# A change to a kernel

A Trainium2 kernel in Tile. Each change is traced through the code before it is run; then its result is given, and at the end why.

## The inputs

From the reference program:

~~~python
D_MODEL = 1024
BATCH = 1
SEQ = 256
DEPTH = 2
N_A_LAYERS = DEPTH // 2
N_B_LAYERS = DEPTH - N_A_LAYERS
A_CHUNK = 128
A_GROUPS = 8
A_WIDTH = 2 * D_MODEL
A_GROUP_DIM = A_WIDTH // A_GROUPS
B_HEADS = 16
B_HEAD_DIM = D_MODEL // B_HEADS
B_BLOCK = 256
B_TOPK = 3
B_QCHUNK = 32
N_EXPERTS = 64
TOP_K = 8
N_GROUPS = 8
TOPK_GROUPS = 4
EXPERT_DIM = 256
SHARED_DIM = 256
ROUTED_SCALE = 2.5
MOE_ROW_BLOCK = 128
RMS_EPS = 1e-6
LN_EPS = 1e-5
NEG_INF = -1e30
DEPTH_2 = 4
N_MIXERS = 3
BLOCK = 128
ROPE_THETA = 10000.0
NORM_EPS = 1e-6
A_HEADS = 8
A_HEAD_DIM = D_MODEL // (2 * A_HEADS)
A_V_DIM = 2 * A_HEAD_DIM
A_IN = 4 * A_HEADS * A_HEAD_DIM + A_HEADS * A_V_DIM
B_HEAD_DIM_2 = D_MODEL // B_HEADS
B_IN = 3 * B_HEADS * B_HEAD_DIM_2
C_HEADS = 16
C_KV_HEADS = 2
C_GROUP = C_HEADS // C_KV_HEADS
C_HEAD_DIM = 64
WINDOW = 128
C_IN = (C_HEADS + 2 * C_KV_HEADS) * C_HEAD_DIM
ROPE_DIM = 64
FFN_HIDDEN = -(-8 * D_MODEL // (3 * 256)) * 256
N_A = (DEPTH_2 + 2) // 3
def setup_inputs(seed=0):
    out = dict(first_inputs(seed))
    for name, value in second_inputs(seed + 1).items():
        if name != "x":
            out[name + "_2"] = value
    return out
def setup_inputs(seed=0):
    import zlib
    import numpy as np
    out = dict(_drawn_inputs(seed))
    spreads = {}
    factors = {'norm_mix': 6.261,
     'a_b_in': 4.754,
     'a_ln_g': 8.0,
     'a_ln_b': 8.0,
     'a_b_s': 5.034,
     'kv_norm': 8.0,
     'kv_ada_b': 2.694,
     'c_sinks_2': 4.524,
     'norm_ffn': 5.451,
     'moe_bias': 4.111}
    for name, (base, spread) in spreads.items():
        noise = np.random.default_rng([zlib.crc32(name.encode()), seed]).standard_normal(out[name].shape)
        drawn = base * np.exp(spread * noise) if base else spread * noise
        out[name] = __import__('jax').numpy.asarray(drawn.astype(out[name].dtype))
    for name, factor in factors.items():
        out[name] = (out[name] * factor).astype(out[name].dtype)
    return out
~~~

## The kernel

This version passes the check below. Parts that the changes do not touch are left out, as marked.

~~~python
import math
from contextlib import ExitStack, nullcontext
import concourse.bass as bass
import concourse.tile as tile
from concourse import mybir
from numpy import float32 as np_f32
F32 = mybir.dt.float32
F32R = mybir.dt.float32r
BF16 = mybir.dt.bfloat16
I32 = mybir.dt.int32
AF = mybir.ActivationFunctionType
OP = mybir.AluOpType
AX = mybir.AxisListType
D = 1024
S = 256
NE = 64
RMS_EPS = 1e-6
LN_EPS = 1e-5
NEG = -1e30
RINGN = 3
ORDER = [('k', 0, 0), ('q', 0, 0), ('v', 0, 1), ('k', 1, 2), ('q', 1, 2), ('v', 1, 2)]
MORDER = [('k', 0, 0), ('q', 0, 0), ('v', 0, 1), ('k', 1, 2), ('q', 1, 2), ('v', 1, 2)]
WSTEPS = 2
R2 = 7
GMLP_TAGS = dict(z8=2, wT=1, uu=2, h4=4, ob=16, kx=4, gr=1, n2=5, j=1, a1=2, ar=1, hw=3, lw=3)
MOBA_TAGS = dict(rn=2, qz=2, h4=8, ob=8, kx=2, v=2, gr=1, n2=4, ro=2, sm=2, pt=4, j=1, a1=4, ar=1, hw=3, lw=3)
TAGS2 = dict(rn=4, rp=2, qz=2, h4=4, ob=8, kx=2, v=2, gr=1, n2=3, ro=2, sm=2, pt=3, j=1, a1=4, hw=4, lw=4)
MOE_TAGS = dict(a8=1, xg=2, x8=2, kx=4, gr=1, n2=4, a1=6, r2=R2, vv=3, ar=1, j=1)
BANKS1 = dict(A=3, B=2, C=2, E=1)
BANKS2 = dict(A=4, B=2, C=2)
BANKSX = dict(G=2, X=2, C=1, Y=2, E=1)
DENSE = 2
CLASSES = [(128, 10), (64, 20), (32, 32)]
OFFSETS = {128: 0.3, 64: 0.5, 32: 0.9}
MANY = 54
CAPS = [S] * DENSE + [c for c, n in CLASSES for _ in range(n)]
def place_order():
    out = [((r + 0.5) / DENSE, 0, ("full", r)) for r in range(DENSE)]
    r = DENSE
    for c, n in CLASSES:
        m = 128 // c
        out += [((j + OFFSETS[c]) * m / n, m, ("part", r + j, n // m, c)) for j in range(n // m)]
        r += n
    return [x for _, _, x in sorted(out)]
class Net:
    def __init__(self, ctx, tc, ins, out, taps=None, upto=None):
        self.tc, self.nc, self.i, self.out = tc, tc.nc, ins, out
        self.upto = upto
        e = ctx.enter_context
        self.cst = e(tc.tile_pool(name="cst", bufs=1))
        self.ring = e(tc.tile_pool(name="ring", bufs=RINGN))
        self.sm = e(tc.tile_pool(name="sm", bufs=34))
        self.colp = e(tc.tile_pool(name="colp", bufs=14))
        self.stack = ExitStack()
        ctx.callback(self.stack.close)
    def phase(self, tags, banks, first=(), small=False):
        self.stack.close()
        self.ps = self.stack.enter_context(self.tc.tile_pool(name="ps", bufs=1, space=bass.MemoryType.PSUM,
                                                             reuse_waits="tile"))
        self.banks = banks
        self.pa = self.stack.enter_context(self.tc.tile_pool(name="pa", bufs=1, reuse_waits="tile")) if first else None
        self.first = first
        self.pp = self.stack.enter_context(self.tc.tile_pool(name="pp", bufs=1, reuse_waits="tile"))
        self.rp = self.stack.enter_context(self.tc.tile_pool(name="rp", bufs=1, reuse_waits="tile")) if small else None
        self.tags = tags
        self.nload = 0
    def T(self, tag, shape, dt=F32):
        pool = self.pa if tag in self.first else self.pp
        return pool.tile([128] + list(shape), dt, name=tag, tag=tag, bufs=self.tags[tag])
    def ts(self, n, p=128, dt=F32):
        return self.sm.tile([p, n], dt, name="sm", tag="sm", padded_shape=[128, 8])
    def col(self):
        return self.colp.tile([128, 8], F32, name="col", tag="col")
    def pw(self, tag, shape=(512,)):
        return self.ps.tile([128] + list(shape), F32, name=tag, tag=tag, bufs=self.banks[tag])
    def consts(self):
        nc, c = self.nc, self.cst
        it = self.T("a1", [128], I32)
        nc.gpsimd.iota(it, pattern=[[1, 128]], base=0, channel_multiplier=-1)
        self.ident = c.tile([128, 128], F32, name="ident")
        nc.vector.tensor_scalar(self.ident, it, 0.0, None, op0=OP.is_equal)
        self.gt = c.tile([128, 128], F32, name="gt")
        nc.vector.tensor_scalar(self.gt, it, 0.0, None, op0=OP.is_gt)
        self.le = c.tile([128, 128], F32, name="le")
        nc.vector.tensor_scalar(self.le, it, 0.0, None, op0=OP.is_le)
        self.ones = c.tile([128, 128], F32, name="ones")
        nc.vector.memset(self.ones, 1.0)
        self.sel = c.tile([128, 128], F32, name="sel")
        nc.vector.memset(self.sel, 0.0)
        for g in range(4):
            nc.vector.memset(self.sel[32 * g:32 * g + 1, :], 1.0)
        self.io = c.tile([128, S], F32, name="io")
        nc.gpsimd.iota(self.io, pattern=[[1, S]], base=0, channel_multiplier=0,
                       allow_small_or_imprecise_dtypes=True)
        self.pio = c.tile([128, 2], F32, name="pio")
        nc.gpsimd.iota(self.pio, pattern=[[128, 2]], base=0, channel_multiplier=1,
                       allow_small_or_imprecise_dtypes=True)
        self.mhalf = c.tile([128, 2], F32, name="mhalf")
        nc.vector.memset(self.mhalf, -0.5)
    def load(self, srcs, shape, cond=None):
        srcs = srcs if isinstance(srcs, list) else [srcs]
        r = self.tags.get("r2", 0)
        n = RINGN + r
        self.nload += 1
        if (self.nload * r) // n > (self.nload - 1) * r // n:
            t = self.T("r2", shape)
        else:
            t = self.ring.tile([128] + list(shape), F32, name="w", tag="w")
        if cond is not None:
            self.nc.gpsimd.memset(t, 0.0)
        for j, src in enumerate(srcs):
            self.nc.sync.dma_start(t if len(srcs) == 1 else t[:, j], src, cond=cond)
        return t
    def parts(self, f, h, l):
        self.nc.scalar.copy(h, f)
        self.nc.vector.tensor_sub(l, f, h.bitcast(F32))
    def split(self, w):
        h = self.T("hw", list(w.shape[1:]), F32R)
        l = self.T("lw", list(w.shape[1:]), F32R)
        n = w.shape[1] // min(4, w.shape[1])
        for a in range(0, w.shape[1], n):
            self.parts(w[:, a:a + n], h[:, a:a + n], l[:, a:a + n])
        return h, l
    def colload(self, src):
        t = self.col()
        self.nc.gpsimd.dma_start(t, src.rearrange("(p k) -> p k", k=8))
        return t
    def bc(self, src, n):
        return bass.AP(tensor=src.tensor, offset=src.offset, ap=[[0, 128], [1, n]])
    def row(self, tag, src, n):
        t = self.T(tag, [n])
        self.nc.gpsimd.dma_start(t, self.bc(src, n))
        return t
    def rstd(self, srcs, n, eps):
        nc = self.nc
        if len(srcs) == 1:
            srcs = [srcs[0][:, 0:n // 2], srcs[0][:, n // 2:n]]
        ss = self.ts(len(srcs))
        for j, s in enumerate(srcs):
            junk = self.T("j", [s.shape[1]], BF16)
            nc.scalar.activation(junk, s, AF.Square, scale=1.0 / math.sqrt(n), accum_out=ss[:, j:j + 1])
        r, a = self.ts(1), self.ts(1)
        nc.vector.tensor_scalar(a, ss[:, 0:1], ss[:, 1:2], eps, op0=OP.add, op1=OP.add)
        nc.gpsimd.tensor_tensor(r, a, self.mhalf[:, 0:1], op=OP.pow)
        return r
    def norm_row(self, x, r=None):
        r = r or self.rstd([x], D, RMS_EPS)
        xn = self.T("kx", [D])
        self.nc.vector.tensor_scalar(xn, x, r, None, op0=OP.mult)
        return xn
    def rows_to(self, xn, mods, f):
        nc = self.nc
        ps = [self.pw("C", (4, 128)), self.pw("C" if self.banks["C"] > 1 else "G", (4, 128))]
        for k in (0, 2, 4, 6, 1, 3, 5, 7):
            nc.tensor.transpose(ps[k % 2][:, k // 2], xn[:, bass.ds(k, 128, step=8)], self.ident)
        for n, (g, sh) in enumerate(mods):
            for odd in range(2):
                ks = bass.ds(odd, 4, step=2)
                o = f(n, ks)
                for j in range(4):
                    k = slice(2 * j + odd, 2 * j + odd + 1)
                    if odd:
                        nc.vector.tensor_scalar(o[:, j], ps[1][:, j], g[:, k], sh[:, k], op0=OP.mult, op1=OP.add)
                    else:
                        nc.scalar.activation(o[:, j], ps[0][:, j], AF.Identity, scale=g[:, k], bias=sh[:, k])
                yield n, ks, o
    def to_T(self, xn, *mods):
        h = [(self.T("h4", [8, 128], F32R), self.T("h4", [8, 128], F32R)) for _ in mods]
        for n, ks, f in self.rows_to(xn, mods, lambda n, ks: self.T("n2", [4, 128])):
            self.parts(f, h[n][0][:, ks], h[n][1][:, ks])
        return h
    def to_T_scaled(self, x, g):
        nc = self.nc
        h, l = self.T("h4", [8, 128], F32R), self.T("h4", [8, 128], F32R)
        ps = [self.pw("C", (4, 128)) for _ in range(2)]
        for k in (0, 2, 4, 6, 1, 3, 5, 7):
            nc.tensor.transpose(ps[k % 2][:, k // 2], x[:, bass.ds(k, 128, step=8)], self.ident)
        for k in range(8):
            p = ps[k % 2][:, k // 2]
            nc.scalar.activation(h[:, k], p, AF.Copy, scale=g[:, k:k + 1])
            nc.vector.scalar_tensor_tensor(l[:, k], p, g[:, k:k + 1], h[:, k].bitcast(F32),
                                           op0=OP.mult, op1=OP.subtract)
        return h, l
    def scales(self, t, r, rope):
        rn = self.T("rn", [2])
        self.nc.vector.tensor_scalar(rn[:, 0:1], r, 0.125, None, op0=OP.mult)
        self.nc.vector.tensor_copy(rn[:, 1:2], r)
        self.rn[t] = rn
        if rope:
            self.rp[t] = self.T("rp", [2, 2, 64])
            self.nc.vector.tensor_scalar(self.rp[t], self.rope[:, :, t], rn[:, 1:2], None, op0=OP.mult)
    def to_full(self, xn, g, sh):
        hf = self.T("a8", [8, S])
        for t in range(2):
            for _ in self.rows_to(xn[t], [(g, sh)], lambda n, ks: hf[:, ks, 128 * t:128 * t + 128]):
                pass
        return hf
    def mm3(self, out, wa, xa, start, stop):
        nc = self.nc
        nc.tensor.matmul(out, wa[0], xa[0], start=start, stop=False)
        nc.tensor.matmul(out, wa[0], xa[1], start=False, stop=False)
        nc.tensor.matmul(out, wa[1], xa[0], start=False, stop=stop)
    def units_of(self, w, c0, n):
        wv = w.rearrange("(p k) n -> p k n", k=8)
        kn = 2048 // n
        return [self.load(wv[:, kn * j:kn * j + kn, c0:c0 + n], [kn, n]) for j in range(8 // kn)]
    def proj_rows(self, h, units, n, tag="A"):
        ws = [self.split(u) for u in units]
        kn = 8 // len(units)
        ps = [self.pw(tag), self.pw(tag)]
        for t in range(2):
            for k in range(8):
                hw, lw = ws[k // kn]
                if len(hw.shape) == 4:
                    wk = hw[:, :, k % kn, :], lw[:, :, k % kn, :]
                    o = ps[t][:, 0:n].rearrange("p (a b) -> p a b", a=2)
                else:
                    wk = hw[:, k % kn, :], lw[:, k % kn, :]
                    o = ps[t][:, 0:n]
                self.mm3(o, (h[t][0][:, k], h[t][1][:, k]), wk, k == 0, k == 7)
        return ps
    def out_unit(self, w, u):
        return self.load(w.rearrange("(m p) n -> p m n", p=128)[:, 2 * u:2 * u + 2], [2, D])
    def acc_units(self, accs, items, first, last, hold=None):
# ... lines 225 to 227 left out
        for t in range(2):
            tk = slice(t * 128, t * 128 + 128)
            for n, (a, w) in enumerate(items):
                end = last and n == len(items) - 1
                with self.tc.issue_after(ins) if t and n == hold else nullcontext():
                    mh = [(m, half) for m in range(2) for half in range(2)]
                    for m, half in sorted(mh, key=lambda x: x[::-1]) if end else mh:
                        st = first and n == 0 and m == 0
                        sp = end and m == 1
                        for (x, y, s0, s1) in ((0, 0, st, False), (0, 1, False, False), (1, 0, False, sp)):
                            ins = nc.tensor.matmul(accs[t][half], a[m][x][:, tk],
                                                   w[y][:, m, half * 512:half * 512 + 512], start=s0, stop=s1).ins
    def accs(self):
        return [[self.pw("A"), self.pw("A")], [self.pw("A"), self.pw("E" if "E" in self.banks else "A")]]
    def ada_init(self):
        nc = self.nc
# ... lines 244 to 247 left out
        self.brow = self.cst.tile([128, D], F32, name="brow")
# ... lines 249 to 251 left out
        self.eb = self.cst.tile([128, 2, NE], F32, name="eb")
        for li in range(2):
            nc.scalar.dma_start(self.eb[:, li], self.bc(self.i["moe_bias"][li], NE))
        self.crep = self.cst.tile([128, 8, 32], F32, name="crep")
        nc.vector.tensor_copy(self.crep, sc[:, :, None].to_broadcast([128, 8, 32]))
    def ada_steps(self, w, b, n, kind, res, place=0):
        nc = self.nc
        st = {}
        def unit(half, j):
            if half == 0 and j == 0:
                if kind == "col":
                    st["b"] = self.colload(b[n * D:(n + 1) * D])
                    res["v"] = self.col()
                else:
                    res["v"] = self.T("gr", [D])
            c0 = n * D + half * 512
            t = self.load(w.rearrange("(p k) n -> p k n", k=8)[:, 4 * j:4 * j + 4, c0:c0 + 512], [4, 512])
# ... lines 269 to 271 left out
                nc.tensor.matmul(st["ps"][32 * g:32 * g + 32], self.crep[:, 4 * j + g], t[:, g],
                                 start=j == 0, stop=j == 1)
            if j == 0:
                return
            row = self.T("ar", [512])
            nc.scalar.copy(row, st["ps"])
            q = self.pw("E")
            if kind == "col":
# ... lines 280 to 283 left out
                nc.vector.tensor_add(res["v"][hp], q[hp, 0:8], st["b"][hp])
            else:
                cs = slice(half * 512, half * 512 + 512)
                one = slice(32 * place, 32 * place + 1)
# ... lines 288 to 291 left out
    def gain(self, g, sc):
        r = self.col()
        self.nc.vector.scalar_tensor_tensor(r, sc, 1.0, g, op0=OP.add, op1=OP.mult)
        return r
    def mix_weights(self):
        nc, i = self.nc, self.i
        self.wT = self.T("wT", [8, 128])
        self.bs = self.cst.tile([128, 8], F32, name="bs")
        ws = self.T("kx", [8, 128])
        br = self.T("a1", [128])
        nc.gpsimd.dma_start(ws, i["a_w_s"][0].rearrange("g t s -> t g s"))
        nc.gpsimd.dma_start(br[0:8], i["a_b_s"][0])
# ... lines 304 to 314 left out
    def gmlp(self, h, fill):
# ... lines 316 to 318 left out
        st = self.sm.tile([128, 2, 4, 6], F32, name="bst", tag="bst", bufs=1)
        for q in range(4):
            bv = self.row("n2", i["a_b_in"][0, 2048 + 512 * q:], 512)
            ps = self.proj_rows(h, self.units_of(win, 2048 + 512 * q, 512), 512)
            cs = slice(512 * q, 512 * q + 512)
# ... lines 324 to 329 left out
        for t in range(2):
# ... lines 331 to 335 left out
            nc.vector.tensor_scalar(nm, mv[:, 0:1], r, -1.0, op0=OP.mult, op1=OP.mult)
            sc.append((r, nm))
        y = []
        for q in range(4):
            cs = slice(512 * q, 512 * q + 512)
            lg = self.row("n2", i["a_ln_g"][0, 512 * q:], 512)
            lb = self.row("n2", i["a_ln_b"][0, 512 * q:], 512)
            bu = self.row("n2", i["a_b_in"][0, 512 * q:], 512)
            for t in range(2):
                nc.scalar.activation(z[t][:, cs], z[t][:, cs], AF.Identity, scale=sc[t][0], bias=sc[t][1])
# ... lines 346 to 376 left out
    def add_gated(self, accs, g, t):
        nc = self.nc
        for half in range(2):
            cs = slice(512 * half, 512 * half + 512)
            y = self.T("n2", [512])
            nc.vector.tensor_mul(y, accs[t][half], g[:, cs])
            nc.vector.tensor_add(self.x[t][:, cs], self.x[t][:, cs], y)
    def swiglu_full(self, hf, wg, wu, wd, out):
        nc = self.nc
        a = self.T("n2", [2, S])
        for m in range(2):
            ps = self.pw("G", (2, S))
            ms = slice(128 * m, 128 * m + 128)
            for q, w in enumerate((wg, wu)):
                for k in range(8):
                    nc.tensor.matmul(ps[:, q], w[:, k, ms], hf[:, k], start=k == 0, stop=k == 7)
            nc.scalar.activation(a[:, m], ps[:, 0], AF.Silu)
            nc.vector.tensor_mul(a[:, m], a[:, m], ps[:, 1])
        for t in range(2):
            for half in range(2):
                cs = slice(512 * half, 512 * half + 512)
                ps = self.pw("Y")
                for m in range(2):
                    nc.tensor.matmul(ps, a[:, m, 128 * t:128 * t + 128], wd[:, m, cs], start=m == 0, stop=m == 1)
                out(t, cs, ps)
    def route(self, hf, li):
        nc, i = self.nc, self.i
        rp = self.rp
        rt = {}
        wr = self.T("n2", [8, NE])
        nc.gpsimd.dma_start(wr, i["moe_router"][li].rearrange("(p k) e -> p k e", k=8))
        eb = self.eb[:, li]
        ps = self.pw("X", (8, NE))
        for t in range(2):
            for k in range(8):
                nc.tensor.matmul(ps[:, t], hf[:, k, t * 128:t * 128 + 128], wr[:, k], start=k == 0, stop=k == 7)
        sc = rp.tile([128, 2, NE], F32, name="sc", tag="sc")
        nc.scalar.activation(sc, ps[:, 0:2], AF.Sigmoid)
        ch = rp.tile([128, 2, NE], F32, name="ch", tag="ch")
        nc.vector.tensor_add(ch, sc, eb[:, None, :].to_broadcast([128, 2, NE]))
        m8 = rp.tile([128, 16, 8], F32, name="m8", tag="m8")
# ... lines 418 to 420 left out
        gs = rp.tile([128, 2, 8], F32, name="gs", tag="gs")
        nc.vector.tensor_add(gs.rearrange("p t g -> p (t g)"), m8[:, :, 0], m8[:, :, 1])
        gk = rp.tile([128, 2, 8], F32, name="gk", tag="gk")
        c1 = rp.tile([128, 2, 8, 8], F32, name="c1", tag="c1")
        c2 = rp.tile([128, 2, 8, 8], F32, name="c2", tag="c2")
# ... lines 426 to 433 left out
        pen = rp.tile([128, 2, 8], F32, name="pen", tag="pen")
# ... lines 435 to 438 left out
        msk = rp.tile([128, 2, NE], F32, name="msk", tag="msk")
        for t in range(2):
            t8 = rp.tile([128, 8], F32, name="t8", tag="t8")
# ... lines 442 to 449 left out
        kr = rp.tile([NE, NE], F32, name="kr", tag="kr")
        nc.vector.scalar_tensor_tensor(kr, pc[0:NE, 0], 64.0, self.io[0:NE, 0:NE], op0=OP.mult, op1=OP.subtract)
        cc = rp.tile([NE, 1], F32, name="cc", tag="cc")
        nc.vector.tensor_copy(cc, pc[0:NE, 1, 0:1])
        kc = rp.tile([NE, 1], F32, name="kc", tag="kc")
        nc.vector.tensor_scalar(kc, cc, 64.0, self.pio[0:NE, 0:1], op0=OP.mult, op1=OP.subtract)
        cmp = rp.tile([NE, NE], F32, name="cmp", tag="cmp")
        rk = rp.tile([NE, 1], F32, name="rk", tag="rk")
        nc.vector.tensor_scalar(cmp, kr, kc, 0.0, op0=OP.is_gt, op1=OP.add, accum_out=rk)
        pm = rp.tile([NE, NE], F32, name="pm", tag="pm")
# ... lines 460 to 463 left out
        ids = rp.tile([1, 2, NE], I32, name="ids", tag="ids")
        rt["chosen"] = nc.vector.tensor_copy(ids, pi[0:1, 0:2]).ins
        rt["ids"] = ids
        wt = rp.tile([128, 2, NE], F32, name="wt", tag="wt")
# ... lines 468 to 473 left out
        mr = rp.tile([128, 2, NE], F32, name="mr", tag="mr")
        wk = rp.tile([128, 2, NE], F32, name="wk", tag="wk")
        pt = self.pw("X", (4, 128))
        for j, src in enumerate((msk, wt)):
            for t in range(2):
                nc.tensor.transpose(pt[0:NE, 2 * j + t], src[:, t], self.ident)
        tT = self.T("n2", [4, 128])[0:NE]
        nc.scalar.copy(tT, pt[0:NE])
        pr = self.pw("X", (8, NE))
# ... lines 483 to 487 left out
        pp = self.pw("X", (8, NE))
# ... lines 489 to 491 left out
        pos = rp.tile([128, 2, NE], F32, name="pos", tag="pos")
# ... lines 493 to 495 left out
        rr = rp.tile([128, 2, NE, 4], F32R, name="rr", tag="rr")
# ... lines 497 to 502 left out
        wo = rp.tile([128, 2, NE], F32, name="wo", tag="wo")
# ... lines 504 to 510 left out
        fl = rp.tile([NE, 2], F32, name="fl", tag="fl")
        nc.vector.tensor_tensor(fl[:, 0:1], po[0:NE, 0, 0:1], self.capc, op=OP.is_gt)
        idc = rp.tile([NE, 1], F32, name="idc", tag="idc")
# ... lines 514 to 517 left out
        q = rp.tile([NE, NE], F32, name="q", tag="q")
# ... lines 519 to 521 left out
        nov = rp.tile([1, 2], I32, name="nov", tag="nov")
# ... lines 523 to 526 left out
        oid = rp.tile([1, 2, NE], I32, name="oid", tag="oid")
# ... lines 528 to 530 left out
    def expert_w(self, li, e, some=None):
        i = self.i
        def one(w, kk):
            src = w[li, bass.ds(e, 1)]
            return src.rearrange("o (p k) n -> p (o k) n", k=8) if kk == 8 else \
                src.rearrange("o (m p) n -> p (o m) n", p=128)
        return (lambda: self.load(one(i["moe_w_gate"], 8), [8, 256], some),
                lambda: self.load(one(i["moe_w_up"], 8), [8, 256], some),
                lambda: self.load(one(i["moe_w_down"], 2), [2, 1024], some))
    def rank_w(self, li, r):
        ids = self.rt["ids"]
        e = self.nc.sync.value_load(ids[0:1, 0, r:r + 1], min_val=0, max_val=NE - 1)
        if r < MANY:
            return self.expert_w(li, e)
        n = self.nc.sync.value_load(ids[0:1, 1, r:r + 1], min_val=0, max_val=S)
        return self.expert_w(li, e, n > 0)
    def add_weighted(self, gate, wcol=None):
        nc = self.nc
        def out(t, cs, ps):
            v = self.T("vv", [512])
            if wcol:
                nc.vector.scalar_tensor_tensor(v, ps, wcol(t), gate["v"][:, cs], op0=OP.mult, op1=OP.mult)
            else:
                nc.vector.tensor_mul(v, ps, gate["v"][:, cs])
            nc.vector.tensor_add(self.x[t][:, cs], self.x[t][:, cs], v)
        return out
    def gather(self, groups, xh, xl, gm, sh):
        nc, rt = self.nc, self.rt
        n = len(groups) * 128
        P = self.T("n2", [2, S], F32R)
        for b, (rs, cap) in enumerate(groups):
            m = 128 // cap
            for t in range(2):
                nc.vector.tensor_tensor(
                    P[:, t, 128 * b:128 * b + 128].rearrange("p (m c) -> p m c", m=m),
                    self.io[:, None, 0:cap].to_broadcast([128, m, cap]),
                    rt["pos"][:, t, rs, None].to_broadcast([128, m, cap]), op=OP.is_equal)
        xg = self.T("xg", [8, S])
        for k in range(0, 8, 2):
            ps = self.pw("X", (2, S))
            for kk in range(2):
                for t in range(2):
                    for q, x in enumerate((xh, xl)):
                        nc.tensor.matmul(ps[:, kk, 0:n], x[:, t, bass.ds(k + kk, 128, step=8)], P[:, t, 0:n],
                                         start=t == 0 and q == 0, stop=t == 1 and q == 1)
                nc.scalar.activation(xg[:, k + kk, 0:n], ps[:, kk, 0:n], AF.Identity,
                                     scale=gm[:, k + kk:k + kk + 1], bias=sh[:, k + kk:k + kk + 1])
        return P, xg
    def group(self, li, b, r0, step, cap, P, xg, gate):
        nc, rt = self.nc, self.rt
        m = 128 // cap
        s0 = 128 * b
        w = [self.rank_w(li, r0 + step * j) for j in range(m)]
        wg = [f[0]() for f in w]
        wu = [f[1]() for f in w]
        wd = [f[2]() for f in w]
        pa = self.pw("C")
        for t in range(2):
            nc.tensor.matmul(pa[:, 0:4 * m].rearrange("p (r c) -> p r c", c=4), P[:, t, s0:s0 + 128],
                             rt["rr"][:, t, bass.ds(r0, m, step=step)], start=t == 0, stop=t == 1)
        tw = self.ts(4)
        for j in range(m):
            js = slice(j * cap, j * cap + cap)
            nc.vector.tensor_copy(tw[js, 0:3], pa[js, 4 * j:4 * j + 3])
        nc.vector.tensor_scalar(tw[:, 0:1], tw[:, 0:1], -1.0, None, op0=OP.add)
        nc.vector.tensor_add(tw[:, 3:4], tw[:, 1:2], tw[:, 2:3])
        pt = self.T("a1", [S], F32R)
        nc.vector.tensor_scalar(pt, self.io, tw[:, 0:1], None, op0=OP.is_equal)
        gu = self.pw("G", (2, 256))
        for q, ww in enumerate((wg, wu)):
            for k in range(8):
                for j in range(m):
                    nc.tensor.matmul(gu[j * cap:j * cap + cap, q],
                                     xg[:, k, s0 + j * cap:s0 + j * cap + cap], ww[j][:, k],
                                     start=k == 0, stop=k == 7)
        a = self.T("a1", [256])
        nc.scalar.activation(a, gu[:, 0], AF.Silu)
        nc.vector.tensor_mul(a, a, gu[:, 1])
        pT = self.pw("C", (4, 128))
        for f in range(2):
            nc.tensor.transpose(pT[:, f], a[:, 128 * f:128 * f + 128], self.ident)
        aT = self.T("a1", [2, 128])
        nc.vector.tensor_copy(aT, pT[:, 0:2])
        yh, yl = self.T("kx", [1024], F32R), self.T("kx", [1024], F32R)
        for half in range(2):
            cs = slice(512 * half, 512 * half + 512)
            py = self.pw("Y")
            for f in range(2):
                for j in range(m):
                    js = slice(j * cap, j * cap + cap)
                    nc.tensor.matmul(py[js], aT[:, f, js], wd[j][:, f, cs], start=f == 0, stop=f == 1)
            v = self.T("vv", [512])
            nc.vector.scalar_tensor_tensor(v, py, tw[:, 3:4], gate["v"][:, cs], op0=OP.mult, op1=OP.mult)
            self.parts(v, yh[:, cs], yl[:, cs])
        for t in range(2):
            for half in range(2):
                cs = slice(512 * half, 512 * half + 512)
                ps = self.pw("Y")
                tk = slice(t * 128, t * 128 + 128)
                nc.tensor.matmul(ps, pt[:, tk], yh[:, cs], start=True, stop=False)
                nc.tensor.matmul(ps, pt[:, tk], yl[:, cs], start=False, stop=True)
                nc.vector.tensor_add(self.x[t][:, cs], self.x[t][:, cs], ps)
    def moe_consts(self):
        nc, c = self.nc, self.cst
        self.low8 = c.tile([128, 8, 8], F32, name="low8")
        nc.vector.memset(self.low8, 1.0)
        nc.gpsimd.affine_select(self.low8, self.low8, pattern=[[1, 8], [-1, 8]], compare_op=OP.is_gt, fill=0.0,
                                base=0, channel_multiplier=0)
        self.caps = c.tile([128, NE], F32, name="caps")
        j = 0
        while j < NE:
            n = j
            while n < NE and CAPS[n] == CAPS[j]:
                n += 1
            nc.vector.memset(self.caps[:, j:n], float(CAPS[j]))
# ... lines 646 to 648 left out
        self.capc = c.tile([NE, 1], F32, name="capc")
        nc.vector.tensor_copy(self.capc, p[0:NE, 0, 0:1])
    def moe(self, li, xn, g, sh, gate, gates, early=(), late=()):
        nc, i = self.nc, self.i
        with self.tc.high_priority(offset=500):
            hf = self.to_full(xn, g, sh)
            self.rt = rt = self.route(hf, li)
        xh, xl = self.T("x8", [2, D], F32R), self.T("x8", [2, D], F32R)
        with self.tc.issue_after(rt["chosen"]):
            for t in range(2):
                self.parts(xn[t], xh[:, t], xl[:, t])
        early = list(early)
        for f in gates + early[0:4]:
            f()
        self.swiglu_full(hf, self.load(i["sh_w_gate"][li].rearrange("(p k) n -> p k n", k=8), [8, 256]),
                         self.load(i["sh_w_up"][li].rearrange("(p k) n -> p k n", k=8), [8, 256]),
                         self.load(i["sh_w_down"][li].rearrange("(m p) n -> p m n", p=128), [2, D]),
                         self.add_weighted(gate))
        for f in early[4:]:
            f()
        order = place_order()
        part = [(bass.ds(x[1], 128 // x[3], step=x[2]), x[3]) for x in order if x[0] == "part"]
        late = list(late)
        nl = len(late)
        done = 0
        for n, x in enumerate(order):
            if x[0] == "full":
                r = x[1]
                w = [f() for f in self.rank_w(li, r)]
                self.swiglu_full(hf, *w, self.add_weighted(gate, lambda t, r=r: rt["w"][:, t, r:r + 1]))
            else:
                if done % 2 == 0:
                    P, xg = self.gather(part[done:done + 2], xh, xl, g, sh)
                self.group(li, done % 2, *x[1:], P, xg, gate)
                done += 1
            while late and (nl - len(late)) * len(order) < (n + 1) * nl:
                late.pop(0)()
        self.overflow(li, hf, gate)
    def overflow(self, li, hf, gate):
        nc, tc, rt = self.nc, self.tc, self.rt
        n = nc.values_load(rt["nov"][0:1, 0:1], min_val=0, max_val=NE)
        with tc.For_i(0, n, 1) as j:
            e = nc.sync.value_load(rt["oid"][0:1, 0, bass.ds(j, 1)], min_val=0, max_val=NE - 1)
            r = nc.vector.value_load(rt["oid"][0:1, 1, bass.ds(j, 1)], min_val=0, max_val=NE - 1)
            wc = self.ts(2)
            nc.vector.tensor_copy(wc, rt["wo"][:, :, bass.ds(r, 1)].rearrange("p t o -> p (t o)"))
            w = [f() for f in self.expert_w(li, e)]
            self.swiglu_full(hf, *w, self.add_weighted(gate, lambda t: wc[:, t:t + 1]))
    def attn_consts(self):
        nc, c = self.nc, self.cst
        self.ib = c.tile([128, 128], BF16, name="ib")
        nc.vector.tensor_copy(self.ib, self.ident)
        self.mc = c.tile([128, 128], BF16, name="mc")
        nc.vector.memset(self.mc, 0.0)
        nc.gpsimd.affine_select(self.mc, self.mc, pattern=[[-1, 128]], compare_op=OP.is_ge, fill=NEG,
                                base=0, channel_multiplier=1)
        self.mw = c.tile([128, 128], BF16, name="mw")
        nc.vector.memset(self.mw, 0.0)
        nc.gpsimd.affine_select(self.mw, self.mw, pattern=[[1, 128]], compare_op=OP.is_gt, fill=NEG,
                                base=0, channel_multiplier=-1)
        z = c.tile([128, 3, 128], F32, name="mstk")
        nc.vector.memset(z, -1.0)
        for b in (0, 2):
            nc.gpsimd.affine_select(z[:, b], z[:, b], pattern=[[1, 128]], compare_op=OP.is_gt, fill=0.0,
                                    base=0, channel_multiplier=-1)
        self.mstk = z
    def attn_tiles(self):
        self.rn, self.rp = [None, None], [None, None]
        self.qz = [self.T("qz", [2, 4, S]) for _ in range(2)]
        for a in range(2):
            for qz in self.qz:
                for b in range(2):
                    self.nc.gpsimd.memset(qz[64 * a:64 * a + 64, 1 - a, 2 * b:2 * b + 2], 0.0)
    def second_consts(self):
# ... lines 723 to 726 left out
        for inst, layer in ((0, 0), (1, 3)):
# ... lines 728 to 735 left out
            lam = c.tile([128, 1], F32, name=f"lam{inst}")
            nc.vector.tensor_sub(lam, s[:, 1:2], s[:, 0:1])
            nc.vector.tensor_scalar(lam, lam, -li, None, op0=OP.add)
            sg = c.tile([128, 1], F32, name=f"sg{inst}")
            nc.gpsimd.dma_start(sg, i["a_subln_2"][inst].rearrange("(p o) -> p o", o=1))
            nc.vector.tensor_scalar(sg, sg, 1.0 - li, None, op0=OP.mult)
            self.lam.append(lam)
            self.sg.append(sg)
        self.sk = c.tile([128, 16], F32, name="sinks")
        nc.gpsimd.dma_start(self.sk, self.bc(i["c_sinks_2"][0], 16))
    def rope_tables(self):
        nc, c = self.nc, self.cst
        pi = c.tile([128, 2], I32, name="posi")
        nc.gpsimd.dma_start(pi, self.i["positions_2"][0].rearrange("(t p) -> p t", p=128))
        pf = c.tile([128, 2], F32, name="posf")
# ... lines 751 to 760 left out
        for off, add in ((0.25, math.pi / 2), (0.0, 0.0)):
# ... lines 762 to 771 left out
            nc.scalar.activation(f, r, AF.Sin)
            out.append(f)
        cos, sin = out
        self.rope = c.tile([128, 2, 2, 2, 64], F32, name="rope")
        for s, f in enumerate((0.125, 1.0)):
            for h in range(2):
                cs = slice(32 * h, 32 * h + 32)
                nc.vector.tensor_scalar(self.rope[:, s, :, 0, cs], cos, f, None, op0=OP.mult)
                nc.vector.tensor_scalar(self.rope[:, s, :, 1, cs], sin, f if h else -f, None, op0=OP.mult)
    def do_rope(self, ps, n, s, t, out):
        nc = self.nc
        a = ps.rearrange("p (h d) -> p h d", d=64)
        b, e = self.T("n2", [n, 64]), self.T("n2", [n, 64])
        nc.vector.tensor_tensor(b, a, self.rp[t][:, s, 0, None, :].to_broadcast([128, n, 64]), op=OP.mult)
        for h in range(2):
            o, q = slice(32 * h, 32 * h + 32), slice(32 - 32 * h, 64 - 32 * h)
            nc.vector.tensor_tensor(e[:, :, o], a[:, :, q],
                                    self.rp[t][:, s, 1, None, o].to_broadcast([128, n, 32]), op=OP.mult)
        nc.vector.tensor_tensor(out.rearrange("p (h d) -> p h d", d=64), b, e, op=OP.add)
    def rows_T(self, rows, nb):
        ps = self.pw("C", (4, 128))
        for b in range(nb):
            self.nc.tensor.transpose(ps[:, b], rows[:, 128 * b:128 * b + 128], self.ident)
        return ps[:, 0:nb]
    def rows(self, ps, t, rope, s):
        r = self.T("ro", [512])
        if rope:
            self.do_rope(ps[t], 8, s, t, r)
        else:
            self.nc.scalar.activation(r, ps[t], AF.Copy, scale=self.rn[t][:, s:s + 1])
        return self.rows_T(r, 4)
    def k_T(self, ps, rope):
        k = self.T("kx", [4, S])
        for t in range(2):
            self.nc.scalar.copy(k[:, :, 128 * t:128 * t + 128], self.rows(ps, t, rope, 1))
        return k
    def q_T(self, ps, rope, g):
        nc = self.nc
        for t in range(2):
            p = self.rows(ps, t, rope, 0)
            for a in range(2):
                hs = slice(64 * a, 64 * a + 64)
                eng = nc.scalar.copy if a else nc.vector.tensor_copy
                eng(self.qz[g][hs, a, :, 128 * t:128 * t + 128], p[hs])
    def softmax(self, c, kT, win, sm, sink=None):
        nc = self.nc
        pss = []
        for a in range(2):
# ... lines 820 to 827 left out
            nc.tensor.matmul(ps[:, 2], self.ib, self.mc, start=False, stop=True, skip_group_check=True)
            pss.append(ps)
        mx = self.ts(6)
        m3 = mx.rearrange("p (a b) -> p a b", b=3)
        for a in range(2):
            nc.vector.tensor_reduce(m3[:, a], pss[a][:, 0:3], axis=AX.X, op=OP.max)
        nm = self.ts(4)
        n2 = nm.rearrange("p (a b) -> p a b", b=2)
        nc.vector.tensor_tensor(m3[:, :, 1], m3[:, :, 1], m3[:, :, 2], op=OP.max)
        if sink is not None:
            nc.vector.tensor_tensor(m3[:, :, 0:2], m3[:, :, 0:2], sink[:, :, None].to_broadcast([128, 2, 2]), op=OP.max)
        nc.vector.tensor_scalar(n2, m3[:, :, 0:2], -1.0, None, op0=OP.mult)
        su = self.ts(4)
        for a in range(2):
            nc.scalar.activation(sm[:, a, 0], pss[a][:, 0], AF.Exp, bias=nm[:, 2 * a:2 * a + 1],
                                 accum_out=su[:, 2 * a:2 * a + 1])
            nc.scalar.activation(sm[:, a, 1:3], pss[a][:, 1:3], AF.Exp, bias=nm[:, 2 * a + 1:2 * a + 2],
                                 accum_out=su[:, 2 * a + 1:2 * a + 2])
        if sink is not None:
            es = self.ts(4)
            nc.vector.tensor_tensor(es.rearrange("p (a b) -> p a b", b=2), n2,
                                    sink[:, :, None].to_broadcast([128, 2, 2]), op=OP.add)
            nc.scalar.activation(es, es, AF.Exp)
            nc.vector.tensor_add(su, su, es)
        return su
    def pT(self, p):
        nc = self.nc
        ps = self.pw("C", (4, 128))
        for b in range(3):
            nc.tensor.transpose(ps[:, b], p[:, b], self.ident)
        o = self.T("pt", [3, 128])
        nc.scalar.copy(o, ps[:, 0:3])
        return o
    def pv_pair(self, pts, vs):
        nc = self.nc
        o = self.pw("C")[:, 0:S]
        for a in range(2):
            nc.tensor.matmul(o[64 * a:64 * a + 64], vs(a, 0), pts[a][:, 0:2].rearrange("p b q -> p (b q)"),
                             start=True, stop=False)
        for a in range(2):
            nc.tensor.matmul(o[64 * a:64 * a + 64, 128:256], vs(a, 1), pts[a][:, 2], start=False, stop=True)
        return o
# ... lines 870 to 882 left out
    def stick_pair(self, c, kT, vs, out):
        nc = self.nc
        st, pts = [], []
        for a in range(2):
# ... lines 887 to 900 left out
            nc.vector.tensor_mul(l, l, self.mstk)
            st.append((ps, fl, z, l))
        yield
        for ps, fl, z, l in st:
# ... lines 905 to 910 left out
            for b in (0, 2):
                nc.gpsimd.affine_select(p[:, b], p[:, b], pattern=[[1, 128]], compare_op=OP.is_gt, fill=0.0,
                                        base=0, channel_multiplier=-1)
            pts.append(p)
        yield c // 4
        self.parts(self.pv_pair(pts, vs), *out)
    def diff_head(self, c, kT, v, lam, sg, out):
# ... lines 918 to 932 left out
        ss, a, r = self.ts(2), self.ts(2), self.ts(2)
        on = self.T("a1", [2, 128])
        for t in range(2):
            nc.scalar.activation(on[:, t], o[:, t], AF.Square, scale=rs[:, t:t + 1], accum_out=ss[:, t:t + 1])
# ... lines 937 to 945 left out
    def stages(self, n, ready=2):
        for _ in range(n):
            if self.coming:
                self.under.append([self.coming.pop(0)(), None])
            for e in list(self.under):
                if e[1] is not None and e[1] >= ready:
                    continue
                with self.tc.high_priority(offset=500):
                    e[1] = next(e[0], self)
                if e[1] is self:
                    self.under.remove(e)
    def attend(self, wq, q0, hq, wk, k0, hk, wv, v0, hv, wo, rope, core, order=ORDER, fill=lambda: None):
# ... lines 958 to 963 left out
        for what, g, steps in order:
            c0 = 512 * g
            if what == "k":
                ps = self.proj_rows(hk, self.units_of(wk, k0 + c0, 512), 512)
                self.stages(steps, ready)
                kT[g] = self.k_T(ps, rope)
            elif what == "q":
                ps = self.proj_rows(hq, self.units_of(wq, q0 + c0, 512), 512)
                self.stages(steps, ready)
                self.q_T(ps, rope, g)
                self.coming += [lambda c=c, g=g, n=4 * g + c: core(
                    n, kT[g][:, c], v[g][:, :, 128 * c:128 * c + 128], self.of_chunk(o, n)) for c in range(4)]
            else:
                ps = self.proj_rows(hv, self.units_of(wv, v0 + c0, 512), 512)
                self.stages(steps, ready)
# ... lines 979 to 981 left out
            fill()
        while self.under or self.coming:
            self.stages(1)
        return self.attn_out(o, wo)
    @staticmethod
    def of_chunk(o, n):
        return o[n // 2][0][:, n % 2], o[n // 2][1][:, n % 2]
    def attn_out(self, o, wo):
        accs = self.accs()
        it = [(tuple(self.of_chunk(o, 2 * u + m) for m in range(2)), self.out_unit(wo, u)) for u in range(4)]
        self.acc_units(accs, it, True, True, max(4 - self.tags["hw"], 0))
        return accs
    @staticmethod
    def of_pair(v):
        return lambda a, t: v[:, t, 64 * a:64 * a + 64]
    def moba(self, hk, hq, fill):
        i = self.i
        return self.attend(i["b_w_q"][0], 0, hq, i["kv_w_k"], 0, hk, i["kv_w_v"], 0, hk, i["b_w_o"][0], False,
                           lambda c, k, v, o: self.softmax_pair(c, k, self.of_pair(v), False, o), MORDER, fill)
    def stick(self, h):
        w = self.i["b_w_in_2"][0]
        with self.tc.issue_after(self.silu):
            self.tables = self.nc.scalar.preload_act_table_set("natural_log_exp_and_others").ins
        return self.attend(w, 0, h, w, 1024, h, w, 2048, h, self.i["b_w_out_2"][0], False,
                           lambda c, k, v, o: self.stick_pair(c, k, self.of_pair(v), o))
    def diff(self, h, inst):
        i = self.i
        w = i["a_w_in_2"][inst]
        return self.attend(w, 0, h, w, 1024, h, w, 2048, h, i["a_w_out_2"][inst], True,
                           lambda c, k, v, o: self.diff_head(c, k, v, self.lam[inst], self.sg[inst], o))
    def window(self, h):
# ... lines 1013 to 1015 left out
        ps = self.proj_rows(h, self.units_of(w, 1024, 256), 256)
        v, kT = self.T("v", [2, 128]), self.T("kx", [2, S])
        for t in range(2):
            nc.scalar.activation(v[:, t], ps[t][:, 128:256], AF.Copy, scale=self.rn[t][:, 1:2])
            r, d = self.T("a1", [128]), self.T("a1", [2, 2, 64])
            self.do_rope(ps[t][:, 0:128], 2, 1, t, r)
            nc.vector.tensor_copy(d, r.rearrange("p (h d) -> p h d", d=64)[:, :, None].to_broadcast([128, 2, 2, 64]))
            nc.scalar.copy(kT[:, :, 128 * t:128 * t + 128], self.rows_T(d.rearrange("p h e d -> p (h e d)"), 2))
        self.under, self.coming = [], []
        for g in range(2):
            self.q_T(self.proj_rows(h, self.units_of(w, 512 * g, 512), 512), True, g)
            self.coming += [lambda g=g, n=4 * g + c: self.softmax_pair(
                n, kT[:, g], lambda a, t: v[:, t, 64 * g:64 * g + 64], True, self.of_chunk(o, n),
                self.sk[:, 2 * n:2 * n + 2])
                for c in range(4)]
            self.stages(WSTEPS if g == 0 else 4)
        while self.under or self.coming:
            self.stages(1)
        return self.attn_out(o, i["c_w_out_2"][0])
    def ffn(self, h, li):
        nc, i = self.nc, self.i
        nu = i["ffn_w_gate_2"].shape[2] // 256
        wg = i["ffn_w_gate_2"][li].rearrange("(p k) n -> p k n", k=8)
        wu = i["ffn_w_up_2"][li].rearrange("(p k) n -> p k n", k=8)
        accs, pend = None, []
        for u in range(nu):
            cs = slice(256 * u, 256 * u + 256)
            un = [self.load([wg[:, 4 * j:4 * j + 4, cs], wu[:, 4 * j:4 * j + 4, cs]], [2, 4, 256]) for j in range(2)]
            ps = self.proj_rows(h, un, 512, "B" if u else "A")
            acts = []
            for t in range(2):
                s = self.T("a1", [256])
                self.silu = nc.scalar.activation(s, ps[t][:, 0:256], AF.Silu, scale=self.rn[t][:, 1:2]).ins
                nc.vector.scalar_tensor_tensor(s, ps[t][:, 256:512], self.rn[t][:, 1:2], s, op0=OP.mult, op1=OP.mult)
                acts.append(s)
            if u == 1:
                accs = self.accs()
            if pend and u < nu - 2:
                self.acc_units(accs, [pend.pop(0)], u == 1, False)
            ah, al = self.T("ob", [2, S], F32R), self.T("ob", [2, S], F32R)
            pt = self.pw("C", (2, 2, 128))
            for t in range(2):
# ... lines 1058 to 1060 left out
                self.parts(pt[:, t], ah[:, :, tk], al[:, :, tk])
            pend.append((tuple((ah[:, m], al[:, m]) for m in range(2)), self.out_unit(i["ffn_w_down_2"][li], u)))
        self.acc_units(accs, pend, False, True, 0)
        return accs
    def add_normed(self, accs, g, t):
        nc = self.nc
        ys = []
        for half in range(2):
            y = self.T("n2", [512])
            nc.vector.tensor_mul(y, accs[t][half], g[:, 512 * half:512 * half + 512])
            ys.append(y)
        r = self.rstd(accs[t], D, RMS_EPS)
        for half in range(2):
            xs = self.x[t][:, 512 * half:512 * half + 512]
            nc.vector.scalar_tensor_tensor(xs, ys[half], r, xs, op0=OP.mult, op1=OP.add)
    def second(self, h):
        ng = self.i["norm_gains_2"]
        for li in range(4):
# ... lines 1079 to 1108 left out
    def store(self):
        for t in range(2):
            self.nc.sync.dma_start(self.out[0, 128 * t:128 * t + 128], self.x[t])
    def start(self):
        self.x = [self.cst.tile([128, D], F32, name=f"x{t}") for t in range(2)]
        for t in range(2):
            self.nc.sync.dma_start(self.x[t], self.i["x"][0, 128 * t:128 * t + 128])
    def run(self):
# ... lines 1117 to 1123 left out
        R = [[{} for _ in range(6)] for _ in range(2)]
        K = [{}, {}]
        def steps(li, *ns):
            return [f for n in ns for f in self.ada_steps(i["ada_w"][li], i["ada_b"][li], n, kinds[n], R[li][n], 2 * li + n // 3)]
# ... lines 1128 to 1133 left out
        def fill():
            for f in todo[0:2]:
                f()
            del todo[0:2]
        def rest():
            while todo:
                fill()
# ... lines 1141 to 1153 left out
        with self.tc.high_priority(offset=500):
# ... lines 1155 to 1178 left out
        with self.tc.high_priority(offset=500):
# ... lines 1180 to 1208 left out
def build(tc, ins, out, taps=None, upto=None):
    with ExitStack() as ctx:
        n = Net(ctx, tc, ins, out, taps, upto)
        ctx.enter_context(tc.manual_schedule(engines={mybir.EngineType.SP}))
        n.run()
_INS = ["x", "c", "ada_w", "ada_b", "norm_mix", "norm_ffn", "a_w_in", "a_b_in", "a_ln_g", "a_ln_b", "a_w_s", "a_b_s",
# ... lines 1215 to 1218 left out
def kernel(**inputs):
# ... lines 1220 to 1224 left out
    for name in _INS:
        a = np.ascontiguousarray(inputs[name])
        arrays[f"in_{name}_dram"] = a
        ins[name] = nc.dram_tensor(f"in_{name}_dram", a.shape, mybir.dt.from_np(a.dtype), kind="ExternalInput").ap()
    out = nc.dram_tensor("out_0_dram", (1, S, D), F32, kind="ExternalOutput").ap()
# ... lines 1230 to 1234 left out
~~~

## The check

Each version is built for the chip and then run in the instruction-level simulator with its race detector on. The run must end, and the outputs must be finite and agree with the reference within bounds. A version can fail by a data race, a semaphore race, a deadlock, NaN or inf, wrong values, a read of memory that it has not written, or a refusal by the build. The simulator fills memory that was never written with NaN and refuses most reads of bytes that still belong to an earlier tile. Tile gives a tile its slot at its first write; tiles of one tag take their slots in the order in which the code first writes them, while other ready work may be reordered; a deadlock over slots is found when the kernel is built. The race detector takes semaphore waits and drains, with what follows from them, as order. Queue order serves between TensorE's matmuls and transposes, except in the row-tile case below; on another engine it does not order a compute instruction's write after an earlier compute instruction's read, whatever the distance. It also counts as data races, when nothing orders them, two engines on one PSUM bank and 32-partition quadrant, reads included; two matmuls from different row tiles of one tiling mode into one bank and quadrant; and two Pool instructions in which different Q7 cores both read or both write the same 16 partitions, the cores being counted from each operand's start partition. A wait on an engine's compute instruction covers its earlier compute instructions. Most reads of SBUF or PSUM bytes last written under another tensor's name are refused, padding included.

## Change 1, to the kernel above

~~~diff
--- before.py
+++ after.py
@@ -21,7 +21,7 @@
 ORDER = [('k', 0, 0), ('q', 0, 0), ('v', 0, 1), ('k', 1, 2), ('q', 1, 2), ('v', 1, 2)]
 MORDER = [('k', 0, 0), ('q', 0, 0), ('v', 0, 1), ('k', 1, 2), ('q', 1, 2), ('v', 1, 2)]
 WSTEPS = 2
-R2 = 7
+R2 = 6
 GMLP_TAGS = dict(z8=2, wT=1, uu=2, h4=4, ob=16, kx=4, gr=1, n2=5, j=1, a1=2, ar=1, hw=3, lw=3)
 MOBA_TAGS = dict(rn=2, qz=2, h4=8, ob=8, kx=2, v=2, gr=1, n2=4, ro=2, sm=2, pt=4, j=1, a1=4, ar=1, hw=3, lw=3)
 TAGS2 = dict(rn=4, rp=2, qz=2, h4=4, ob=8, kx=2, v=2, gr=1, n2=3, ro=2, sm=2, pt=3, j=1, a1=4, hw=4, lw=4)
@@ -32,7 +32,7 @@
 DENSE = 2
 CLASSES = [(128, 10), (64, 20), (32, 32)]
 OFFSETS = {128: 0.3, 64: 0.5, 32: 0.9}
-MANY = 54
+MANY = 44
 CAPS = [S] * DENSE + [c for c, n in CLASSES for _ in range(n)]
 def place_order():
     out = [((r + 0.5) / DENSE, 0, ("full", r)) for r in range(DENSE)]
@@ -63,7 +63,7 @@
         self.pp = self.stack.enter_context(self.tc.tile_pool(name="pp", bufs=1, reuse_waits="tile"))
         self.rp = self.stack.enter_context(self.tc.tile_pool(name="rp", bufs=1, reuse_waits="tile")) if small else None
         self.tags = tags
-        self.nload = 0
+        self.nload, self.slots, self.turn = 0, [], -1
     def T(self, tag, shape, dt=F32):
         pool = self.pa if tag in self.first else self.pp
         return pool.tile([128] + list(shape), dt, name=tag, tag=tag, bufs=self.tags[tag])
@@ -103,10 +103,18 @@
         n = RINGN + r
         self.nload += 1
         if (self.nload * r) // n > (self.nload - 1) * r // n:
-            t = self.T("r2", shape)
+            k = len(self.slots)
+            new = k < r
+            if new:
+                self.slots.append(self.T("r2", [2048]))
+            else:
+                k = self.turn = (self.turn + 1) % r
+            a, b = shape
+            t = self.slots[k].rearrange("p (a b) -> p a b", a=a)
         else:
+            new = True
             t = self.ring.tile([128] + list(shape), F32, name="w", tag="w")
-        if cond is not None:
+        if cond is not None and new:
             self.nc.gpsimd.memset(t, 0.0)
         for j, src in enumerate(srcs):
             self.nc.sync.dma_start(t if len(srcs) == 1 else t[:, j], src, cond=cond)
~~~

### Trace

1. The hunks in order.
- `R2 = 6`: `MOE_TAGS["r2"]` falls from 7 to 6 slots; `n = RINGN + r` in `load` becomes 9.
- `MANY = 44`: ranks 44 to 53 now load their weights with `cond = n > 0`, as ranks 54 to 63 did.
- `phase`: resets `slots` to `[]` and `turn` to -1 with `nload`.
- `load`, first part: the r2 branch makes at most `r` tiles `[128, 2048]` of tag `r2` per phase, then reuses them by `turn` through a `rearrange` view.
- `load`, second part: the GpSimd `memset(t, 0.0)` runs only when `new`; ring tiles of tag `w` are always new.

2. Which loads go to r2? The test is `(nload * 6) // 9 > (nload - 1) * 6 // 9`. For `nload` 0 to 9 the floor is 0, 0, 1, 2, 2, 3, 4, 4, 5, 6. Loads 1, 4, 7, 10 go to the ring; loads 2, 3, 5, 6, 8, 9 make slots 0 to 5. Load 11 finds `k = 6`, `new` false, `turn = 0`; load 12 takes slot 1, load 14 slot 2. Two r2 loads on one slot are exactly 9 loads apart. With `r = 0` the test is `0 > 0`, so phases without `r2` never enter the branch.

3. Do the shapes fit? `a, b = shape` needs two entries. The shapes are `[8, 256]` and `[2, 1024]` for experts, `[4, 512]` in `ada_steps`, `[2, D]` in `out_unit`, `[kn, n]` with `kn = 2048 // n` in `units_of`: 2048 elements each, so `a=a` gives the right `b`. The three-entry `[2, 4, 256]` is in `ffn`, and `TAGS2` has no `r2`; the phase calls in `run` are left out. Space falls by 8192 bytes per partition. Six tiles in six slots cannot block each other.

4. A skipped DMA into a reused slot. With `cond` false and `new` false, nothing writes `t`. The slot's tile was written in full at creation, by a DMA or by the `memset`, under the same tile name, so the read finds written, finite weights of an earlier load. The count `n` is zero for such a rank; in `group` its slots have `P` columns matched against `rt["pos"]`, and `tw` comes from `P` times `rt["rr"]`. If no token matches, `tw[:, 0]` is -1, `pt` has no one in those rows and `tw[:, 3:4]` is 0, so finite rows add nothing. The lines that form `pos` and `rr` are left out. This suspicion closes as far as the printed lines go.

5. Reuse of a tile in program order. Before the change each `load` gave a fresh tile, and a group holding more tiles than slots only waited for releases. Now a second DMA into `self.slots[k]` is a write to the same tile. Tile tracks RAW, WAR and WAW from the access history in code order, so a read traced after the second DMA gets the second DMA's data. Is any slot loaded twice before its first contents are read in code order?

6. `group` issues all loads first:
`wg = [f[0]() for f in w]`, `wu = [f[1]() for f in w]`, `wd = [f[2]() for f in w]`,
and the first reader is the later matmul with `ww[j][:, k]`. That is `3 * m` consecutive loads, `m = 128 // cap`. For cap 128 it is 3 loads and for cap 64 it is 6, both within the distance of 9, so no slot repeats. `swiglu_full` takes 3 loads; `unit` in `ada_steps` loads one and reads it directly after. For cap 32, `m = 4` and there are 12 loads: positions 0 to 3 are `wg[0..3]`, 4 to 7 `wu[0..3]`, 8 to 11 `wd[0..3]`. Positions 0, 1, 2 pair with 9, 10, 11. Of any three consecutive loads two go to r2, so two of these pairs share a tile:
- start at `nload` of the form 3i+1: position 0 is ring; `wg[1]` shares with `wd[2]`, `wg[2]` with `wd[3]`.
- start at 3i+2: `wg[0]` with `wd[1]`, `wg[1]` with `wd[2]`.
- start at 3i: `wg[0]` with `wd[1]`, `wg[2]` with `wd[3]`.
The offset depends on left-out loads in `run`, and every offset gives two collisions. The gate matmul then reads `w_down` bytes, viewed as `[8, 256]`, in place of `w_gate`.

7. Which ranks are hit? The cap 32 class has `n = 32`, starts at rank 2 + 10 + 20 = 32, and `place_order` gives `("part", 32 + j, 8, 32)` for j = 0 to 7. A group holds ranks 32+j, 40+j, 48+j, 56+j. First group: 32, 40, 48, 56; j = 4: 36, 44, 52, 60; last: 39, 47, 55, 63. The damaged gates belong to two of the ranks 32+j, 40+j, 48+j. The overwrite is conditional for `wd[2]` and `wd[3]` always, and for `wd[1]` when j is 4 or more; `wd[1]` of ranks 40 to 43 is unconditional. It is skipped only when the overwriting rank has no token, and harmless only when the damaged rank has none.

8. Do these ranks carry tokens? There are 256 × 8 = 2048 assignments over 64 experts per layer, ranked by count. `moe_bias` is scaled by 4.111, which may empty the tail, and `MANY` at 54, then 44, suggests the empty ranks start near there. For the first offset the damage needs rank 48+j non-empty; for the other two it needs rank 40+j non-empty with rank 32+j at least as full. Over 8 groups and two layers, no damage at all is unlikely. `late` loads between groups, if `run` passes any, could also shift the offset. The affected tokens get `Silu` of a wrong projection, finite, scaled by their routed weight, and four later layers carry the error on.

9. Could a deadlock come first? The ring has 3 slots and a cap 32 group puts 4 loads there, at positions p, p+3, p+6, p+9 with p in 0 to 2. The fourth, a `wd`, needs the release of `wg[p]`, which needs the gate matmuls, which now wait on the later DMAs into their shared slots. All these DMAs sit on `nc.sync` under `manual_schedule(engines={SP})`. Take p = 0: position 9, `wd[1]`, is the fourth ring load and waits for `wg[0]`'s last reader, the matmul at q = 0, k = 7, j = 0. The matmuls into `gu` run in program order, so that one follows k = 0, j = 1, which reads the slot of `wg[1]`, last written by position 10, issued on SP behind position 9. The same `gu` tile is written by all of them. With SP kept in code order this is a cycle.

10. The other offsets. With p = 1, position 10 waits on `wg[1]`'s readers; the matmul k = 0, j = 2 precedes k = 7, j = 1 and reads the slot of `wg[2]`, written by position 11, behind 10 on SP: a cycle again. With p = 2, position 11 waits on `wg[2]`'s readers, while the shared slots are written at 9 and 10, ahead of it: no cycle. All group loads come in multiples of 3, so p is fixed except for the ada loads. The printed code does not give p, but `late` units interleaved with the groups, if `run` passes any, would move it through several values, and each of two layers has its own. The cycle could be broken only if matmuls into different partitions of `gu` were reordered, or SP's DMAs moved; the manual schedule on SP stands against the second. Step 8's wrong values would be seen only if the build finished.

11. Weighing. The overwrite of step 6 is certain in structure and makes a pass very unlikely. The slot cycle of steps 9 and 10 arises for two of three offsets, needs only one of 16 groups, and would be met at build, before any value is compared. It rests on SP and TensorE keeping code order and on an offset set by left-out lines. The forecast is a deadlock, with wrong values the close second should every group fall on p = 2 or the scheduler reorder the matmuls.

Verdict before the run: it deadlocks (chance of passing: 4 in 100).

### Result

The version deadlocked.

~~~text
DeadlockException: Deadlock detected!
Tile xg_3079 (needed by I-3085, InstActivation from kernel.py::584) is waiting for a slot of tag 'xg' (without tag= or offset=, a tile's tag is its name) of pool 'pp' (bufs=2); all of that tag's slots are held by xg_2507, xg_2837.
Tile X_3102 (needed by I-3103, InstMatmult from kernel.py::582) is waiting for a slot of tag 'X' (without tag= or offset=, a tile's tag is its name) of pool 'ps' (bufs=2); all of that tag's slots are held by X_3080, X_3091.
Tile w_2620 (needed by I-2621, InstMemset from kernel.py::118) is waiting for a slot of tag 'w' (without tag= or offset=, a tile's tag is its name) of pool 'ring' (bufs=3); all of that tag's slots are held by w_2607, w_2611, w_2615.
If the tiles on a line above must be live at the same time, raise bufs= for their tag or give some of them another tag.
  line 1238, in kernel: with tile.TileContext(nc) as tc:
~~~

## Trying a fix

Step 10 found this. w_2620, awaited by memset I-2621, is likely `wd[2]` at p = 1; w_2607, w_2611 and w_2615 are then `wg[1]`, `wu[0]`, `wu[3]`. The xg_3079 and X_3102 lines are later work blocked behind it. Tracing `wd` after the gate matmuls also cures step 6.

~~~diff
--- before.py
+++ after.py
@@ -592,5 +592,4 @@
         wg = [f[0]() for f in w]
         wu = [f[1]() for f in w]
-        wd = [f[2]() for f in w]
         pa = self.pw("C")
         for t in range(2):
@@ -613,4 +612,5 @@
                                      start=k == 0, stop=k == 7)
         a = self.T("a1", [256])
+        wd = [f[2]() for f in w]
         nc.scalar.activation(a, gu[:, 0], AF.Silu)
         nc.vector.tensor_mul(a, a, gu[:, 1])
~~~

At most eight loads now precede the `gu` readers, below the reuse distance of nine. Later `wd` writes wait for reads already traced, and those reads need no `wd`. SP keeps its DMA order, and no tile or byte is added. Skipped loads leave finite old weights that zero routing weights cancel. The remaining risk is a second fault hidden by the deadlock, in conditional loads or in the overflow loop's persistent slots; a pass is likely. Chance of passing: 82 in 100.

The patched version passed the check.

The run confirms that the build finishes and that the compared values agree, so the deadlock and the overwrite are both gone for the check; the patched version was not run on a chip. The patch cures the fault and keeps every line of the change. It gives up only the early code position of `wd`. That skipped loads do no harm, and which load `w_2620` is, rest partly on left-out lines.

## Why change 1 failed

A read depends on whichever write to the same bytes of its tile was traced last before it, and a lasting tile can be written again too soon. The rule comes from Tile's tracking of accesses in code order. Before the change every load had a fresh tile, so the `gu` matmuls needed only the eight gate and up loads, which the 10 slots could hold.

On a chip. The build stops while the instructions are being ordered, so no program exists and nothing reaches a chip.

The trace in hindsight. Steps 9 and 10 decided it. Step 8 is false in "for the other two it needs rank 40+j non-empty" when j is below 4: `wd[1]` of ranks 40 to 43 loads without a condition, as step 7 says, so the damage then needs only rank 32+j non-empty. Its claim for the first offset holds. Steps 4, 8 and 10 rested on left-out lines (`route`, `run`), and step 8 also on a guess about empty ranks. The result bears out that a group fell on a cycling offset and that no reordering broke the cycle. The `memset` shows that the blocked load was conditional. The wrong values of step 6 were never seen, since the build stopped first; in the patched version the `wd` loads follow the gate reads.

To carry over. When fresh pool tiles are replaced by lasting tiles rewritten in turn, count the loads traced between each load and its last reader against the reuse distance, and check whether a reader now depends on a DMA queued behind a load that waits for a slot the reader must free.
